# Filler matmuls on the tensor engine in its idle stretches across the block, to keep its clock up

A Trainium2 kernel in raw Bass, reviewed for correctness before it was run.

## The reference

~~~python
import math
import jax, jax.numpy as jnp
from jax import lax
import numpy as np
D_MODEL = 1024
BATCH = 1
SEQ = 256
DEPTH = 2
CHUNK = 64
GDN_HEADS = 4
GDN_DK = 128
GDN_DV = 128
CONV_K = 4
GDN_QK = GDN_HEADS * GDN_DK
GDN_V = GDN_HEADS * GDN_DV
CONV_CH = 2 * GDN_QK + GDN_V
SWA_Q_HEADS = 8
SWA_KV_HEADS = 2
SWA_HEAD_DIM = 64
SWA_Q = SWA_Q_HEADS * SWA_HEAD_DIM
SWA_KV = SWA_KV_HEADS * SWA_HEAD_DIM
WINDOW = 128
WINDOW_CHUNKS = WINDOW // CHUNK
ROT_DIM = SWA_HEAD_DIM // 4
ROPE_THETA = 500000.0
D_FF = 3584
N_EXPERTS = 8
TOP_K = 2
EPS = 1e-6
IN_SPLITS = (GDN_QK, GDN_QK, GDN_V, GDN_V, GDN_HEADS, GDN_HEADS,
             SWA_Q, SWA_KV, SWA_KV, D_MODEL, D_MODEL)
IN_WIDTH = sum(IN_SPLITS)
kernel_name = "hybrid_gdn_swa_moe_block"
def rmsnorm(x, w):
    x32 = x.astype(jnp.float32)
    y = x32 * lax.rsqrt(jnp.mean(x32 * x32, axis=-1, keepdims=True) + EPS)
    return (y * w.astype(jnp.float32)).astype(x.dtype)
def modulate(h, shift, scale):
    return h * (1.0 + scale[:, None, :]) + shift[:, None, :]
def l2norm(x):
    return x * lax.rsqrt(jnp.sum(x * x, axis=-1, keepdims=True) + EPS)
def causal_depthwise_conv(x, w):
    ch = x.shape[-1]
    return lax.conv_general_dilated(
        x, w[:, None, :].astype(x.dtype), window_strides=(1,), padding=[(CONV_K - 1, 0)],
        dimension_numbers=("NWC", "WIO", "NWC"), feature_group_count=ch)
def gated_delta_rule(q, k, v, g, beta):
    b_, seq, nh, dk = q.shape
    dv = v.shape[-1]
    n = seq // CHUNK
    to_c = lambda t: t.reshape(b_, n, CHUNK, nh, -1).transpose(0, 3, 1, 2, 4)
    q, k, v = to_c(q), to_c(k), to_c(v)
    g = g.reshape(b_, n, CHUNK, nh).transpose(0, 3, 1, 2)
    beta = beta.reshape(b_, n, CHUNK, nh).transpose(0, 3, 1, 2)
    g_cum = jnp.cumsum(g, axis=-1)
    idx = jnp.arange(CHUNK)
    incl = idx[:, None] >= idx[None, :]
    strict = idx[:, None] > idx[None, :]
    decay = jnp.exp(jnp.where(incl, g_cum[..., :, None] - g_cum[..., None, :], -jnp.inf))
    k_beta = k * beta[..., None]
    v_beta = v * beta[..., None]
    lmat = jnp.where(strict, jnp.einsum('bhncd,bhnsd->bhncs', k_beta, k) * decay, 0.0)
    eye = jnp.eye(CHUNK, dtype=q.dtype)
    t_mat = lax.linalg.triangular_solve(eye + lmat, jnp.broadcast_to(eye, lmat.shape),
                                        left_side=True, lower=True, unit_diagonal=True)
    u = jnp.einsum('bhncs,bhnse->bhnce', t_mat, v_beta)
    w = jnp.einsum('bhncs,bhnsd->bhncd', t_mat, k_beta * jnp.exp(g_cum)[..., None])
    attn_intra = jnp.where(incl, jnp.einsum('bhncd,bhnsd->bhncs', q, k) * decay, 0.0)
    g_last = g_cum[..., -1]
    k_to_end = k * jnp.exp(g_last[..., None] - g_cum)[..., None]
    q_decay = q * jnp.exp(g_cum)[..., None]
    mv = lambda t: jnp.moveaxis(t, 2, 0)
    xs = (mv(q_decay), mv(k_to_end), mv(u), mv(w), mv(attn_intra), mv(g_last))
    def step(state, inp):
        qd, kd, u_c, w_c, a_c, gl = inp
        v_new = u_c - jnp.einsum('bhcd,bhde->bhce', w_c, state)
        o = jnp.einsum('bhcd,bhde->bhce', qd, state) + jnp.einsum('bhcs,bhse->bhce', a_c, v_new)
        state = state * jnp.exp(gl)[..., None, None] + jnp.einsum('bhcd,bhce->bhde', kd, v_new)
        return state, o
    s0 = jnp.zeros((b_, nh, dk, dv), q.dtype)
    _, o = lax.scan(step, s0, xs)
    return o.transpose(1, 0, 3, 2, 4).reshape(b_, seq, nh, dv)
def partial_rope(x, positions):
    half = ROT_DIM // 2
    inv_freq = ROPE_THETA ** (-jnp.arange(0, ROT_DIM, 2, dtype=jnp.float32) / ROT_DIM)
    ang = positions.astype(jnp.float32)[..., None] * inv_freq
    cos = jnp.cos(ang)[:, :, None, :]
    sin = jnp.sin(ang)[:, :, None, :]
    xr = x[..., :ROT_DIM].astype(jnp.float32)
    x1, x2 = xr[..., :half], xr[..., half:]
    rot = jnp.concatenate([x1 * cos - x2 * sin, x2 * cos + x1 * sin], axis=-1)
    return jnp.concatenate([rot.astype(x.dtype), x[..., ROT_DIM:]], axis=-1)
def kv_band(t):
    b_, seq, hk, dh = t.shape
    n = seq // CHUNK
    tp = jnp.pad(t, ((0, 0), ((WINDOW_CHUNKS - 1) * CHUNK, 0), (0, 0), (0, 0)))
    parts = [tp[:, wi * CHUNK: wi * CHUNK + seq].reshape(b_, n, CHUNK, hk, dh)
             for wi in range(WINDOW_CHUNKS)]
    return jnp.concatenate(parts, axis=2)
def sliding_window_sink_attention(q, k, v, sinks):
    b_, seq, hq, dh = q.shape
    n = seq // CHUNK
    grp = SWA_Q_HEADS // SWA_KV_HEADS
    span = WINDOW_CHUNKS * CHUNK
    qc = q.reshape(b_, n, CHUNK, SWA_KV_HEADS, grp, dh)
    kb, vb = kv_band(k), kv_band(v)
    s = jnp.einsum('bnqhgd,bnkhd->bhgnqk', qc, kb).astype(jnp.float32) * (dh ** -0.5)
    kchunk = jnp.arange(n)[:, None] - (WINDOW_CHUNKS - 1) + jnp.arange(span)[None, :] // CHUNK
    s = jnp.where((kchunk >= 0)[:, None, :], s, -jnp.inf)
    sink = sinks.astype(jnp.float32).reshape(SWA_KV_HEADS, grp)[None, :, :, None, None]
    m = jnp.maximum(jnp.max(s, axis=-1), sink)
    p = jnp.exp(s - m[..., None])
    denom = jnp.sum(p, axis=-1) + jnp.exp(sink - m)
    p = (p / denom[..., None]).astype(v.dtype)
    o = jnp.einsum('bhgnqk,bnkhd->bnqhgd', p, vb)
    return o.reshape(b_, seq, hq, dh)
def token_mixer(h, positions, w_in, conv_w, a_log, dt_bias, gdn_norm_w, sinks,
                w_a_out, w_b_out, w_mix_out):
    b_, seq, _ = h.shape
    f32 = jnp.float32
    split_at = np.cumsum(IN_SPLITS)[:-1].tolist()
    (q_a, k_a, v_a, z_a, b_a, a_a, q_b, k_b, v_b, g_a, g_b) = jnp.split(h @ w_in, split_at, axis=-1)
    qkv = jax.nn.silu(causal_depthwise_conv(jnp.concatenate([q_a, k_a, v_a], axis=-1), conv_w))
    q_a, k_a, v_a = jnp.split(qkv, [GDN_QK, 2 * GDN_QK], axis=-1)
    q_a = l2norm(q_a.reshape(b_, seq, GDN_HEADS, GDN_DK).astype(f32)) * (GDN_DK ** -0.5)
    k_a = l2norm(k_a.reshape(b_, seq, GDN_HEADS, GDN_DK).astype(f32))
    v_a = v_a.reshape(b_, seq, GDN_HEADS, GDN_DV).astype(f32)
    beta = jax.nn.sigmoid(b_a.astype(f32))
    g = -jnp.exp(a_log.astype(f32)) * jax.nn.softplus(a_a.astype(f32) + dt_bias.astype(f32))
    o_a = gated_delta_rule(q_a, k_a, v_a, g, beta)
    o_a = rmsnorm(o_a, gdn_norm_w) * jax.nn.silu(z_a.reshape(b_, seq, GDN_HEADS, GDN_DV).astype(f32))
    o_a = o_a.reshape(b_, seq, GDN_V).astype(h.dtype)
    q_b = partial_rope(q_b.reshape(b_, seq, SWA_Q_HEADS, SWA_HEAD_DIM), positions)
    k_b = partial_rope(k_b.reshape(b_, seq, SWA_KV_HEADS, SWA_HEAD_DIM), positions)
    v_b = v_b.reshape(b_, seq, SWA_KV_HEADS, SWA_HEAD_DIM)
    o_b = sliding_window_sink_attention(q_b, k_b, v_b, sinks).reshape(b_, seq, SWA_Q)
    y = jax.nn.sigmoid(g_a) * (o_a @ w_a_out) + jax.nn.sigmoid(g_b) * (o_b @ w_b_out)
    return y @ w_mix_out
def swiglu(h, w_gate, w_up, w_down):
    return (jax.nn.silu(h @ w_gate) * (h @ w_up)) @ w_down
def moe_swiglu(h, router_w, router_b, w_gate, w_up, w_down):
    logits = (h @ router_w).astype(jnp.float32) + router_b.astype(jnp.float32)
    top_v, top_i = lax.top_k(logits, TOP_K)
    wts = jax.nn.softmax(top_v, axis=-1)
    combine = jnp.sum(jax.nn.one_hot(top_i, N_EXPERTS, dtype=jnp.float32) * wts[..., None], axis=-2)
    combine = combine.astype(h.dtype)
    out = jnp.zeros_like(h)
    for e in range(N_EXPERTS):
        out = out + combine[..., e:e + 1] * swiglu(h, w_gate[e], w_up[e], w_down[e])
    return out
def setup_inputs(seed: int = 0) -> dict:
    key = jax.random.key(seed)
    ks = iter(jax.random.split(key, 40))
    f32 = jnp.float32
    normal = lambda shape: jax.random.normal(next(ks), shape, f32)
    nrm = lambda shape, fan_in: normal(shape) * (fan_in ** -0.5)
    n_dense = (DEPTH + 1) // 2
    n_moe = DEPTH // 2
    x = normal((BATCH, SEQ, D_MODEL))
    c = normal((BATCH, D_MODEL))
    positions = (jax.random.randint(next(ks), (BATCH, 1), 0, 4096, dtype=jnp.int32)
                 + jnp.arange(SEQ, dtype=jnp.int32)[None, :])
    ada_w = nrm((DEPTH, D_MODEL, 6 * D_MODEL), D_MODEL)
    ada_b = 0.02 * normal((DEPTH, 6 * D_MODEL))
    norm_mix_w = 1.0 + 0.05 * normal((DEPTH, D_MODEL))
    norm_ffn_w = 1.0 + 0.05 * normal((DEPTH, D_MODEL))
    w_in = nrm((DEPTH, D_MODEL, IN_WIDTH), D_MODEL)
    conv_w = nrm((DEPTH, CONV_K, CONV_CH), CONV_K)
    a_log = jnp.log(jax.random.uniform(next(ks), (DEPTH, GDN_HEADS), f32, 1.0, 16.0))
    dt = jnp.exp(jax.random.uniform(next(ks), (DEPTH, GDN_HEADS), f32, math.log(1e-3), math.log(1e-1)))
    dt_bias = dt + jnp.log(-jnp.expm1(-dt))
    gdn_norm_w = 1.0 + 0.05 * normal((DEPTH, GDN_DV))
    sinks = 0.5 * normal((DEPTH, SWA_Q_HEADS))
    w_a_out = nrm((DEPTH, GDN_V, D_MODEL), GDN_V)
    w_b_out = nrm((DEPTH, SWA_Q, D_MODEL), SWA_Q)
    w_mix_out = nrm((DEPTH, D_MODEL, D_MODEL), D_MODEL)
    ffn_w_gate = nrm((n_dense, D_MODEL, D_FF), D_MODEL)
    ffn_w_up = nrm((n_dense, D_MODEL, D_FF), D_MODEL)
    ffn_w_down = nrm((n_dense, D_FF, D_MODEL), D_FF)
    router_w = nrm((n_moe, D_MODEL, N_EXPERTS), D_MODEL)
    router_b = 0.01 * normal((n_moe, N_EXPERTS))
    moe_w_gate = nrm((n_moe, N_EXPERTS, D_MODEL, D_FF), D_MODEL)
    moe_w_up = nrm((n_moe, N_EXPERTS, D_MODEL, D_FF), D_MODEL)
    moe_w_down = nrm((n_moe, N_EXPERTS, D_FF, D_MODEL), D_FF)
    final_norm_w = 1.0 + 0.05 * normal((D_MODEL,))
    return {"x": x, "c": c, "positions": positions, "ada_w": ada_w, "ada_b": ada_b,
            "norm_mix_w": norm_mix_w, "norm_ffn_w": norm_ffn_w, "w_in": w_in, "conv_w": conv_w,
            "a_log": a_log, "dt_bias": dt_bias, "gdn_norm_w": gdn_norm_w, "sinks": sinks,
            "w_a_out": w_a_out, "w_b_out": w_b_out, "w_mix_out": w_mix_out,
            "ffn_w_gate": ffn_w_gate, "ffn_w_up": ffn_w_up, "ffn_w_down": ffn_w_down,
            "router_w": router_w, "router_b": router_b, "moe_w_gate": moe_w_gate,
            "moe_w_up": moe_w_up, "moe_w_down": moe_w_down, "final_norm_w": final_norm_w}
def reference(x, c, positions, ada_w, ada_b, norm_mix_w, norm_ffn_w, w_in, conv_w, a_log,
              dt_bias, gdn_norm_w, sinks, w_a_out, w_b_out, w_mix_out, ffn_w_gate, ffn_w_up,
              ffn_w_down, router_w, router_b, moe_w_gate, moe_w_up, moe_w_down, final_norm_w):
    c_act = jax.nn.silu(c)
    for layer in range(DEPTH):
        ada = c_act @ ada_w[layer] + ada_b[layer]
        sh1, sc1, gt1, sh2, sc2, gt2 = jnp.split(ada, 6, axis=-1)
        h = modulate(rmsnorm(x, norm_mix_w[layer]), sh1, sc1)
        x = x + gt1[:, None, :] * token_mixer(
            h, positions, w_in[layer], conv_w[layer], a_log[layer], dt_bias[layer],
            gdn_norm_w[layer], sinks[layer], w_a_out[layer], w_b_out[layer], w_mix_out[layer])
        h = modulate(rmsnorm(x, norm_ffn_w[layer]), sh2, sc2)
        j = layer // 2
        if layer % 2 == 0:
            f = swiglu(h, ffn_w_gate[j], ffn_w_up[j], ffn_w_down[j])
        else:
            f = moe_swiglu(h, router_w[j], router_b[j], moe_w_gate[j], moe_w_up[j], moe_w_down[j])
        x = x + gt2[:, None, :] * f
    return rmsnorm(x, final_norm_w)
_drawn_inputs = setup_inputs
def setup_inputs(seed=0):
    import zlib
    import numpy as np
    out = dict(_drawn_inputs(seed))
    spreads = {}
    factors = {'sinks': 8.0, 'router_b': 4.231}
    for name, (base, spread) in spreads.items():
        noise = np.random.default_rng([zlib.crc32(name.encode()), seed]).standard_normal(out[name].shape)
        drawn = base * np.exp(spread * noise) if base else spread * noise
        out[name] = __import__('jax').numpy.asarray(drawn.astype(out[name].dtype))
    for name, factor in factors.items():
        out[name] = (out[name] * factor).astype(out[name].dtype)
    return out
~~~

## The kernel before

This version passed the check below.

Parts that the change does not touch are left out, as marked.

~~~python
import math
from contextlib import ExitStack
import numpy as np
import concourse.bass as bass
from concourse import mybir
F32 = mybir.dt.float32
F32R = mybir.dt.float32r
BF16 = mybir.dt.bfloat16
I32 = mybir.dt.int32
ALU = mybir.AluOpType
ACT = mybir.ActivationFunctionType
AX = mybir.AxisListType
P = 128
EPS = 1e-6
NEG = -1e30
CHUNK = 64
ROPE_THETA = 500000.0
def build_program(nc, x, c, positions, ada_w, ada_b, norm_mix_w, norm_ffn_w, w_in, conv_w, a_log,
                  dt_bias, gdn_norm_w, sinks, w_a_out, w_b_out, w_mix_out, ffn_w_gate, ffn_w_up,
                  ffn_w_down, router_w, router_b, moe_w_gate, moe_w_up, moe_w_down, final_norm_w, out):
    D = x.shape[2]
    T = x.shape[1]
    L = ada_w.shape[0]
    KO = D // P
    TB = T // P
    NCH = T // CHUNK
    H = a_log.shape[1]
    DK = P
    NQH = sinks.shape[1]
    DH = CHUNK
    G = 2
    J = NQH // G
    F = ffn_w_gate.shape[2]
    E = moe_w_gate.shape[1]
    FC = F // 512
    ROT = DH // 4
    HALF = ROT // 2
    C_SWA = 4 * H * DK + 2 * H
    C_GATE = C_SWA + NQH * DH + 2 * G * DH
    C_BA = 4 * H * DK
    CTAPS = conv_w.shape[1]
    assert (D, T, L, H, NQH, E) == (1024, 256, 2, 4, 8, 8) and F % 512 == 0
    PAD = CTAPS - 1
    RAWW = T + PAD
    RING = 6
    UW = 2048
    units = []
    NQ, NQA = 12, 4
# ... lines 49 to 93 left out
    MU = 6 * FC
    NS_MIX, NS_FFN, NS_MOE = 2, 3, 3
# ... lines 96 to 142 left out
    with ctx:
        def sb(name, shape, dt=F32, where=ctx):
            return where.enter_context(nc.sbuf_tensor(name, shape, dt))
        def sem(name):
            return ctx.enter_context(nc.semaphore(name))
        ps = [ctx.enter_context(nc.psum_tensor(f"bank{b}", [P, 512], F32)) for b in range(8)]
        h_rows = nc.dram_tensor("h_rows", (T, D), F32, kind="Internal").ap()
        y_rows = nc.dram_tensor("y_rows", (2 * T + P, D), F32, kind="Internal").ap()
# ... lines 151 to 160 left out
        before_blk = sb("before_blk", [P, P])
        lev_mask = sb("lev_mask", [P, 7, P], BF16)
        am0 = sb("am0", [P, P], BF16)
        am1 = sb("am1", [P, 2 * P], BF16)
# ... lines 165 to 223 left out
        KB = wk(11008, H, T)
        EG = wk(12032, H, T)
        ED = wk(13056, H, T)
        g_rows = [wk(14080, TB, 512), wk(15104, TB, 512), wk(16128, TB, 512)]
        LT = wk(14080, TB * H, P)
        AT = wk(15104, TB * H, P)
        U = wk(16128, TB * H, P)
        X = wk(8192, TB * H, P)
        XT = wk(9216, TB * H, P)
# ... lines 233 to 237 left out
        OT = wk(8192, H, T)
# ... lines 239 to 423 left out
        SETUP_IN = 16 * (2 * L + 4)
        SETUP_B = 16 * (7 + TB)
# ... lines 426 to 429 left out
        COL_NM, COL_NF, COL_CONV = 0, L * KO, 2 * L * KO
        COL_AB, COL_C, COL_GN = P, P + L * 48, P + L * 48 + KO
        att_reader = ["a"] * 3 + ["d"] * 6 + ["a"] * 2 + ["d"] * 2 + ["a"] * 4 + ["d"] * 2
        T_SCORE, T_TURN, T_PV = (3, 5), (9, 13), (11, 17)
        NTASK = len(att_reader)
        NATT_A = att_reader.count("a")
        NATT_D = att_reader.count("d")
# ... lines 437 to 521 left out
        def _(pool):
# ... lines 523 to 552 left out
            for lev in range(7):
# ... lines 554 to 561 left out
                keep(lo_half, [[2 * w, nb], [0, w]], first + w - 1, -1)
                link(pool.tensor_copy(lev_mask[:, lev, :], lev_f[:]))
            link(pool.memset(am0[:], 0.0))
            link(pool.memset(am0[0:CHUNK, CHUNK:2 * CHUNK], NEG))
# ... lines 566 to 616 left out
        def _(act):
# ... lines 618 to 635 left out
            def product(key, by=1):
                ahead(key, by)
                act.wait_ge(split_used, s_of[key] + 1)
            def ada_copy(n, bank):
                act.wait_ge(ada_sum, n)
                act.copy(ada_rows[0:NQ, :], ps[bank][0:NQ, :]).then_inc(ada_row, 1)
            def norm(m, tmp, ready):
                act.activation(stat[:, 15:16], one_c[:], ACT.Sqrt)
# ... lines 644 to 829 left out
            with act.Fori(0, n_items) as i:
                def split(p):
                    act.wait_ge(landed[p % RING],
                                16 * (MU // RING) * i + (level[p % RING] + 16 * (p // RING + 1)))
                    act.wait_ge(split_used, MU * i + (S0 + p - NS_MOE + 1))
                    act.copy(w_hi[p % NS_MOE][:], ring[:, p % RING, :]).then_inc(hi_ready, 1)
                split(0)
                split(1)
                copy_y(i)
                for p, (kind, fc, half) in enumerate(moe_units):
                    if p + 2 < MU:
                        split(p + 2)
                    if kind == "g" and half == 1:
                        act.wait_ge(split_used, MU * i + (S0 + p + 1))
                        act.wait_ge(mh_s, FC * i + max(fc, 1))
                        act.activation(e_g[fc % 2][:], ps[2 * (fc % 2)][:], ACT.Silu).then_inc(ms_s, 1)
                    f = turned_after.get(p)
                    if f is not None:
                        act.wait_ge(mt_ps, FC * i + (f + 2))
                        act.wait_ge(split_used, MU * i + (S0 + (mp[("d", f - 2, 1)] + 1 if f >= 2 else 0)))
                        act.copy(h_hi[f % 2][:].rearrange("p a b -> p (a b)"), ps[4][:]).then_inc(mhh_s, 1)
                    if (kind, fc, half) == ("d", FC - 2, 1):
                        act.wait_ge(ga_s, 2 * i + 4)
                        act.wait_ge(split_used, MU * i + (S0 + mp[("u", FC - 1, 1)] + 1))
                        act.copy(xg_hi[:], e_xf[:]).then_inc(xgh_s, 1)
            copy_y(n_items)
            norm(4, e_tmp, [(xf_s, TB + tb + 1) for tb in range(TB)])
        @block.tensor
        def _(pe):
            def by_token(o, xh, xl, wh, wl, start, stop):
                pe.matmul(o, xh, wh, start=start, stop=False)
                pe.matmul(o, xh, wl, start=False, stop=False)
                return pe.matmul(o, xl, wh, start=False, stop=stop)
            def by_channel(o, wh, wl, xh, xl, start, stop):
                pe.matmul(o, wh, xh, start=start, stop=False)
                pe.matmul(o, wh, xl, start=False, stop=False)
                return pe.matmul(o, wl, xh, start=False, stop=stop)
            def parts(key, k):
                pe.wait_ge(taken, u_of[key] + 1)
                b = buf_of[s_of[key]]
                return (w_hi[b][:].rearrange("p (k n) -> p k n", k=k),
                        w_lo[b][:].rearrange("p (k n) -> p k n", k=k))
            def ada_piece(l, q, bank, first, last):
                pe.wait_ge(taken, u_of[("ada", l, q, 1)] + 1)
                pe.matmul(ps[bank][0:NQ, :], pick[:, NQ - 1 - q:2 * NQ - 1 - q], ada_acc[:, (NQ * l + q) % 2, :],
                          start=first, stop=last).then_inc(ada_sum if last else ada_used, 1)
            def ada_turn(n, bank):
                pe.wait_ge(ada_row, n)
                for t in range(4):
                    ins = pe.transpose(ps[bank][:, NQ * t:NQ * (t + 1)], ada_rows[0:NQ, t * P:(t + 1) * P],
                                       ident[0:NQ, 0:NQ])
                ins.then_inc(ada_ps, 1)
            def tokens(tb):
                return slice(tb * P, (tb + 1) * P)
            def turn_x(m, xn):
                pe.wait_ge(xn_s, 2 * m + 2)
                for kp in range(4):
                    for k in range(2):
                        for tb in range(TB):
                            ins = pe.transpose(ps[4 + kp][:, k * T + tb * P:k * T + (tb + 1) * P],
                                               xn[:, tb, (2 * kp + k) * P:(2 * kp + k + 1) * P], ident[:])
                    ins.then_inc(xnT, 1)
            def one_block(key, bank, t, m=None):
                wh, wl = parts(key, KO)
                for ko in range(KO):
                    if m is not None and t == 0 and ko % 2 == 0:
                        pe.wait_ge(h_s, 4 * m + ko // 2 + 1)
                    ins = by_channel(ps[bank][:, t * T:(t + 1) * T], wh[:, ko, t * P:(t + 1) * P],
                                     wl[:, ko, t * P:(t + 1) * P], hT_hi[:, ko, :], hT_lo[:, ko, :],
                                     ko == 0, ko == KO - 1)
                if t == 1:
                    ins.then_inc(split_used, 1)
            def two_blocks(key, bank, m=None):
                for t in range(2):
                    one_block(key, bank, t, m)
            def gate_row(n, dg, banks):
                pe.wait_ge(gtd_s, n)
                for k in range(2):
                    ins = pe.matmul(ps[banks[k]][:], ones[:],
                                    dg[:, 4 * k:4 * k + 4, :].rearrange("p a b -> p (a b)"), start=True, stop=True)
                ins.then_inc(gt_ps, 1)
            pe.wait_ge(consts, 1)
            pe.wait_ge(setup_in, SETUP_IN)
            pe.transpose(ps[0][:, 0:P], prm_a, ident[:])
            pe.transpose(ps[0][:, P:2 * P], prm_b, ident[:]).then_inc(prm_t, 1)
            for l in range(L):
                if l == 0:
                    pe.wait_ge(cols_s, 1)
                    for q in range(NQA):
                        ada_piece(0, q, 0, q == 0, q == NQA - 1)
                    ada_turn(1, 0)
                turn_x(2 * l, m_xn)
                def narrow(w, bank):
                    for ko in range(KO):
                        ins = pe.matmul(ps[bank][0:2 * H, 0:T], w[:, ko, :], m_tmp[:, ko, :],
                                        start=ko == 0, stop=ko == KO - 1)
                    ins.then_inc(bar_ps, 1)
                def l2(j):
                    pe.wait_ge(sq_s, 4 * l + j + 1)
                    pe.matmul(ps[4 + j][:], ones[:], sq[j % 2], start=True, stop=True).then_inc(l2_ps, 1)
                if l == 0:
                    pe.wait_ge(ada_s, 1)
                for j in range(6):
                    if j >= 2:
                        pe.wait_ge(raw_s, 6 * l + j - 1)
                    two_blocks(("qkvz", l, j), j % 2, None if j else 2 * l)
                    if j == 0:
                        narrow(w_ba[:, l], 2)
                    if j == 1:
                        pe.wait_ge(bar_s, l + 1)
                        for tb in range(TB):
                            ins = pe.transpose(ps[2][:, 8 * tb:8 * tb + 8], ba_rows[0:2 * H, tokens(tb)],
                                               ident[0:2 * H, 0:2 * H])
                        ins.then_inc(ba_ps, 1)
                    if j >= 3:
                        l2(j - 3)
                pe.wait_ge(ba_s, l + 1)
                for kh in range(2):
                    wh, wl = parts(("swq", l, kh), 4)
                    for tb in range(TB):
                        for kk in range(4):
                            ko = 4 * kh + kk
                            ins = by_token(ps[2 + tb][:], hT_hi[:, ko, tokens(tb)], hT_lo[:, ko, tokens(tb)],
                                           wh[:, kk, :], wl[:, kk, :], ko == 0, ko == KO - 1)
                    ins.then_inc(split_used, 1)
                l2(3)
                pe.wait_ge(raw_s, 6 * (l + 1))
                wh, wl = parts(("swkv", l), KO)
                for tb in range(TB):
                    for ko in range(KO):
                        ins = by_token(ps[tb][:, 0:2 * P], hT_hi[:, ko, tokens(tb)], hT_lo[:, ko, tokens(tb)],
                                       wh[:, ko, :], wl[:, ko, :], ko == 0, ko == KO - 1)
                ins.then_inc(split_used, 1)
                pe.wait_ge(sw_s, 6 * l + 2)
                for j in (6, 7):
                    two_blocks(("qkvz", l, j), j - 4)
                def step(t):
                    if t >= 4:
                        att_freed(pe, l, t - 4)
                    return ps[t % 4]
                pe.wait_ge(rot_s, l + 1)
                pe.wait_ge(sw_s, 6 * (l + 1))
                for t in (0, 1):
                    b = step(t)
                    for jj in range(2):
                        for tb in range(TB):
                            j = 2 * t + jj
                            ins = pe.transpose(b[:, jj * T + tb * P:jj * T + (tb + 1) * P],
                                               a_qk[:, tb, 2 * j:2 * j + 2, :].rearrange("p g d -> p (g d)"), ident[:])
                    ins.then_inc(att_ps, 1)
                pe.wait_ge(qkv_s, 8 * (l + 1))
                b = step(2)
                for tb in range(TB):
                    ins = pe.transpose(b[:, tb * P:(tb + 1) * P],
                                       a_qk[:, tb, NQH:NQH + G, :].rearrange("p g d -> p (g d)"), ident[:])
                ins.then_inc(att_ps, 1)
                pe.wait_ge(att_a, NATT_A * l + 3)
                def scores(tb):
                    keys, per = P * (tb + 1), 4 // (tb + 1)
                    for n in range(NQH // per):
                        t = T_SCORE[tb] + n
                        b = step(t)
                        for m in range(per):
                            h = n * per + m
                            g, j = divmod(h, J)
                            rows = slice(g * DH, (g + 1) * DH)
                            ins = pe.matmul(b[:, m * keys:(m + 1) * keys], a_qT[rows, j, tokens(tb)],
                                            a_kT[rows, 0:keys], start=True, stop=True)
                        ins.then_inc(att_ps, 1)
                def turn_p(tb):
                    pe.wait_ge(pn_s, TB * l + tb + 1)
                    for n in range(2 * (tb + 1)):
                        b = step(T_TURN[tb] + n)
                        for m in range(4):
                            h, kb = divmod(4 * n + m, tb + 1)
                            ins = pe.transpose(b[:, m * P:(m + 1) * P], a_s[tb][:, h, tokens(kb)], ident[:])
                        ins.then_inc(att_ps, 1)
                def p_v(tb):
                    for g in range(G):
                        b = step(T_PV[tb] + g)
                        pe.wait_ge(att_a, NATT_A * l + 5 + 4 * tb)
                        for j in range(J):
                            for kb in range(tb + 1):
                                ins = pe.matmul(b[:, j * P:(j + 1) * P], a_v[:, kb, :],
                                                a_pt[:, (g * J + j) * (tb + 1) + kb, :],
                                                start=kb == 0, stop=kb == tb)
                        ins.then_inc(att_ps, 1)
                def spread(lhsT, rows, banks):
                    for tb in range(TB):
                        ins = pe.matmul(ps[banks + tb][:], lhsT, rows[:, tb, :], start=True, stop=True)
                    ins.then_inc(maps, 1)
                scores(0)
                scores(1)
                pe.wait_ge(grow_s, l + 1)
                spread(ones[:], g_rows[0], 4)
                spread(ones[:], g_rows[2], 6)
                turn_p(0)
                pe.wait_ge(kb_s, 2 * (l + 1))
                spread(ones[:], g_rows[1], 4)
                p_v(0)
                turn_p(1)
                pe.wait_ge(exps_s, 6 * l + 2)
                spread(after_blk[:], g_rows[2], 6)
                p_v(1)
                pe.wait_ge(exps_s, 6 * l + 4)
                for tb in range(TB):
                    for h in range(H):
                        ins = pe.matmul(ps[4 + tb][:, h * P:(h + 1) * P], kT[:, h, tokens(tb)],
                                        KB[:, h, tokens(tb)], start=True, stop=True)
                ins.then_inc(lat, 1)
                pe.wait_ge(exps_s, 6 * l + 6)
                for tb in range(TB):
                    for h in range(H):
                        ins = pe.matmul(ps[6 + tb][:, h * P:(h + 1) * P], kT[:, h, tokens(tb)],
                                        qT[:, h, tokens(tb)], start=True, stop=True)
                ins.then_inc(lat, 1)
                pe.wait_ge(att_d, NATT_D * (l + 1))
                one_block(("gate", l, 0), 0, 0)
                pe.wait_ge(lat_s, 2 * l + 1)
                for tb in range(TB):
                    for h in range(H):
                        ins = pe.transpose(ps[2 + tb][:, h * P:(h + 1) * P], LT[:, tb * H + h, :], ident[:])
                ins.then_inc(l0_ps, 1)
                one_block(("gate", l, 0), 0, 1)
                if l == 0:
                    ada_piece(0, 4, 1, True, False)
                pe.wait_ge(inv0, l + 1)
                for lev in range(1, 6):
                    for tb in range(TB):
                        if lev > 1:
                            pe.wait_ge(xx_s, 10 * l + 2 * (lev - 2) + tb + 1)
                        for h in range(H):
                            n = tb * H + h
                            ins = pe.matmul(ps[4 + tb][:, h * P:(h + 1) * P], LT[:, n, :], X[:, n, :],
                                            start=True, stop=True)
                        ins.then_inc(u_ps, 1)
                    pe.wait_ge(gate_s, 8 * l + lev)
                    two_blocks(("gate", l, lev), 0)
                    if l == 0 and lev != 2:
                        ada_piece(0, {1: 5, 3: 6, 4: 7, 5: 8}[lev], 1, False, False)
                    if lev == 5:
                        pe.wait_ge(kgb_s, l + 1)
                        pe.wait_ge(xx_s, 10 * l + 8)
                        for n in range(4):
                            if n == 2:
                                pe.wait_ge(u_s, 10 * (l + 1))
                            src = (vT, kT)[n // 2]
                            for h in range(H):
                                ins = pe.transpose(ps[(6, 7, 4, 5)[n]][:, h * P:(h + 1) * P],
                                                   src[:, h, tokens(n % 2)], ident[:])
                            ins.then_inc(tok_ps, 1)
# ... lines 1081 to 1127 left out
                    for h in range(H):
                        ins = pe.matmul(ps[5][rows, h * P:(h + 1) * P], XT[rows, tb * H + h, rows], src[:, h, :],
                                        start=True, stop=True)
                    ins.then_inc(vn_ps, 1)
                    meanwhile(1)
                    pe.wait_ge(vn_s, NCH * l + n + 1)
                    if n < NCH - 1:
                        for h in range(H):
                            ins = pe.matmul(ps[6][:, h * P:(h + 1) * P], k_tok[rows, tb, h, :], v_new[rows, h, :],
                                            start=True, stop=True)
                        ins.then_inc(su_ps, 1)
                    if n:
                        pe.wait_ge(o_s, NCH * l + n)
                    for h in range(H):
                        o = ps[7][:, h * CHUNK:(h + 1) * CHUNK]
                        if n:
                            pe.matmul(o, state[:, h, :], qT[:, h, here], start=True, stop=False)
                        ins = pe.matmul(o, v_new[rows, h, :], AT[rows, tb * H + h, rows], start=n == 0, stop=True)
                    ins.then_inc(o_ps, 1)
                    if l == 0 and n in (0, 2):
                        ada_piece(0, 9 + n // 2, 1, False, False)
                if l == 0:
                    ada_piece(0, 11, 1, False, True)
                if l == 0:
                    ada_turn(2, 1)
                pe.wait_ge(osq_s, l + 1)
                for n in range(2):
                    ins = pe.matmul(ps[4 + n][:], ones[:], o_sq[:, 2 * n:2 * n + 2, :].rearrange("p a b -> p (a b)"),
                                    start=True, stop=True)
                ins.then_inc(on_ps, 1)
                pe.wait_ge(gate_s, 8 * (l + 1))
                if l == 0:
                    pe.wait_ge(ada_s, 2)
                branch("wb", 1, (0, 1), ob_hi, ob_lo)
                pe.wait_ge(yb_s, 4 * l + 1)
                gate_row(2 * l + 1, m_dg, (2, 3))
                pe.wait_ge(oa_s, l + 1)
                branch("wa", 0, (6, 7), oa_hi, oa_lo)
                branch("wa", 1, (4, 5), oa_hi, oa_lo)
                pe.wait_ge(yb_s, 4 * l + 2)
                pe.wait_ge(gt_s, 2 * l + 1)
                for kh in range(2):
                    pe.wait_ge(y_s, 2 * l + kh + 1)
                    for cc in range(2):
                        wh, wl = parts(("mix", l, cc, kh), 4)
                        for tb in range(TB):
                            for kk in range(4):
                                ko = 4 * kh + kk
                                ins = by_token(ps[2 * cc + tb][:], hT_hi[:, ko, tokens(tb)], hT_lo[:, ko, tokens(tb)],
                                               wh[:, kk, :], wl[:, kk, :], ko == 0, ko == KO - 1)
                            if kh == 1 and cc == 1 and tb == 0:
                                ins.then_inc(first_ps, 1)
                        ins.then_inc(split_used, 1)
                if l == 0:
                    turn_x(1, f_xn)
                    def f_down(i):
                        wh, wl = parts(("fd", i), 2)
                        pe.wait_ge(fhl_s, i + 1)
                        for tb in range(TB):
                            for hf in range(2):
                                for ft in range(2):
                                    cs = slice(hf * 512, (hf + 1) * 512)
                                    ins = by_token(ps[4 + 2 * tb + hf][:], f_hi[i % 2][:, ft, tokens(tb)],
                                                   f_lo[i % 2][:, ft, tokens(tb)], wh[:, ft, cs], wl[:, ft, cs],
                                                   i == 0 and ft == 0, i == 2 * FC - 1 and ft == 1)
                            if i == 2 * FC - 1 and tb == 0:
                                ins.then_inc(first_ps, 1)
                        ins.then_inc(split_used, 1)
                    for i in range(2 * FC):
                        if i:
                            pe.wait_ge(fs_s, i)
                        two_blocks(("fg", i), 0, None if i else 1)
                        if i:
                            pe.wait_ge(fh_s, i)
                        two_blocks(("fu", i), 1)
                        if i:
                            f_down(i - 1)
                        if i < NQ:
                            ada_piece(1, i, 3, i == 0, i == NQ - 1)
                        if i == NQ:
                            ada_turn(3, 3)
                    gate_row(2, f_dg, (2, 3))
                    f_down(2 * FC - 1)
            turn_x(3, e_xn)
            for ko in range(KO):
                if ko % 2 == 0:
                    pe.wait_ge(hmod, 4 * 3 + ko // 2 + 1)
                ins = pe.matmul(ps[2][0:E, 0:T], w_router[:, ko, :], e_tmp[:, ko, :], start=ko == 0, stop=ko == KO - 1)
            ins.then_inc(logit_ps, 1)
            pe.wait_ge(upper_s, 1)
            pe.matmul(ps[3][:, 0:P], ones[:], upper[:], start=True, stop=True)
            pe.matmul(ps[3][:, P:P + 2], upper[:], ones[:, 0:2], start=True, stop=True).then_inc(logit_ps, 1)
            pe.wait_ge(lgr_s, 1)
            for tb in range(TB):
                ins = pe.transpose(ps[2][:, E * tb:E * (tb + 1)], e_y[0:E, tokens(tb)], ident[0:E, 0:E])
            ins.then_inc(logit_ps, 1)
            gate_row(4, e_xf, (0, 1))
            pe.wait_ge(sel_s, 1)
            sel = [lg[:, 6, tb, :] for tb in range(TB)]
            pe.matmul(ps[5][:, 0:E], upper[:], sel[0], start=True, stop=True).then_inc(mt_ps, 1)
            pe.matmul(ps[5][:, E:2 * E], ones[:], sel[0], start=True, stop=False)
            pe.matmul(ps[5][:, E:2 * E], upper[:], sel[1], start=False, stop=True)
            pe.matmul(ps[5][:, 2 * E:3 * E], ones[:], sel[0], start=True, stop=False)
            pe.matmul(ps[5][:, 2 * E:3 * E], ones[:], sel[1], start=False, stop=True).then_inc(pos_ps, 1)
            def gather(piece, done, bank=5):
                if done is not None:
                    pe.wait_ge(ga_s, done)
                for k in range(4):
                    for tb in range(TB):
                        ko = 4 * piece + k
                        ins = pe.matmul(ps[bank][:, k * P:(k + 1) * P], e_xn[:, tb, ko * P:(ko + 1) * P],
                                        e_p[:, tb, :], start=tb == 0, stop=tb == TB - 1)
                ins.then_inc(ga_ps, 1)
            def slot_rows(j, bank):
                for tb in range(TB):
                    ins = pe.matmul(ps[bank][:, 0:4], e_p[:, tb, :], tok_c[:, tb, :],
                                    start=tb == 0, stop=tb == TB - 1)
                ins.then_inc(ix_ps, 1)
            def turn_rows(piece):
                for k in range(4):
                    ko = 4 * piece + k
                    ins = pe.transpose(ps[5][:, k * P:(k + 1) * P], e_xn[:, 0, ko * P:(ko + 1) * P], ident[:])
                ins.then_inc(ga_ps, 1)
            pe.wait_ge(p_s, 1)
            gather(0, None)
            gather(1, None, 4)
            slot_rows(0, 3)
            pe.wait_ge(route_s, 1)
            n_items = pe.value_load(meta[0:1, 0:1], min_val=E, max_val=E + 3)
            with pe.Fori(0, n_items) as i:
                for p, (kind, fc, half) in enumerate(moe_units):
                    b = p % NS_MOE
                    pe.wait_ge(taken, MU * i + (U0 + p + 1))
                    if kind in "gu":
                        if p == 0:
                            pe.wait_ge(xg_s, i + 1)
                        if half == 0:
                            pe.wait_ge(ms_s if kind == "g" else mh_s, FC * i + max(fc, 1))
                        wh, wl = (w[b][:].rearrange("p (k n) -> p k n", k=4) for w in (w_hi, w_lo))
                        bank = ps[2 * (fc % 2) + (kind == "u")]
                        for kk in range(4):
                            ko = 4 * half + kk
                            ins = by_token(bank[:], xg_hi[:, ko, :], xg_lo[:, ko, :], wh[:, kk, :], wl[:, kk, :],
                                           ko == 0, ko == KO - 1)
                    else:
                        if half == 0:
                            pe.wait_ge(mhl_s, FC * i + (fc + 2))
                            if fc == 0:
                                pe.wait_ge(y_c, 2 * i + 2)
                        wh, wl = (w[b][:].rearrange("p (k n) -> p k n", k=2) for w in (w_hi, w_lo))
                        for hf in range(2):
                            for ft in range(2):
                                f = 2 * half + ft
                                cs = slice(hf * 512, (hf + 1) * 512)
                                ins = by_token(ps[6 + hf][:], h_hi[fc % 2][:, f, :], h_lo[fc % 2][:, f, :],
                                               wh[:, ft, cs], wl[:, ft, cs], fc == 0 and f == 0,
                                               fc == FC - 1 and f == 3)
                    ins.then_inc(split_used, 1)
                    f = turned_after.get(p)
                    if f is not None:
                        pe.wait_ge(mh_s, FC * i + (f + 2))
                        pe.wait_ge(mhl_s, FC * i + (f + 1))
                        for k in range(4):
                            ins = pe.transpose(ps[4][:, k * P:(k + 1) * P], e_h[f % 2][:, k * P:(k + 1) * P], ident[:])
                        ins.then_inc(mt_ps, 1)
                    if p == mp[("g", 2, 0)]:
                        pe.wait_ge(p_s, i + 2)
                        pe.wait_ge(ga_s, 2 * i + 2)
                        slot_rows(i + 1, 5)
                    if p == mp[("g", 5, 0)]:
                        pe.wait_ge(xr_in, 16 * i + 16)
                        pe.wait_ge(ix_s, i + 2)
                        turn_rows(0)
                    if p == mp[("g", 5, 1)]:
                        pe.wait_ge(ga_s, 2 * i + 3)
                        turn_rows(1)
            pe.wait_ge(pw_s, 1)
            pe.wait_ge(ga_s, 2 * n_items + 2)
            for tb in range(TB):
                ins = pe.transpose(ps[5][:, tb * P:(tb + 1) * P], e_pw[:, tb, :], ident[:])
            ins.then_inc(pwt_ps, 1)
            pe.wait_ge(pwt_s, 1)
# ... lines 1310 to 1315 left out
        def _(dve):
# ... lines 1317 to 1408 left out
            def rotary_angles():
# ... lines 1410 to 1429 left out
                dve.tensor_scalar(ang[:, 5, :], ang[:, 0, :], 3.1415925, -3.1415925, ALU.min,
                                  ALU.max).then_inc(rope_pre, 1)
            def ada_columns(n, l, bank, q0, q1):
                dve.wait_ge(ada_ps, n)
                dve.tensor_tensor(adac[:, l, 4 * q0:4 * q1].rearrange("p (q t) -> p q t", t=4),
                                  ps[bank][:, 0:48].rearrange("p (t q) -> p q t", t=4)[:, q0:q1],
                                  cols[:, COL_AB + 48 * l + 4 * q0:COL_AB + 48 * l + 4 * q1]
                                  .rearrange("p (q t) -> p q t", t=4), ALU.add).then_inc(ada_s, 1)
# ... lines 1438 to 1440 left out
            for l in range(L):
# ... lines 1442 to 1559 left out
                dve.wait_ge(lat_s, 2 * l + 2)
                link(dve.tensor_tensor(U, LT, wide(lev_mask[:, 6, :], [P, TB * H, P], 1), ALU.mult))
                link(dve.tensor_tensor(XT, eye, U, ALU.subtract))
                dve.wait_ge(l0_ps, l + 1)
                for tb in range(TB):
                    ins = dve.tensor_tensor(U[:, tb * H:(tb + 1) * H, :],
                                            ps[2 + tb][:].rearrange("p (h c) -> p h c", h=H),
                                            wide(lev_mask[:, 0, :], [P, H, P], 1), ALU.mult)
                link(ins)
                dve.tensor_tensor(X, eye, U, ALU.subtract).then_inc(inv0, 1)
                ahead(("gate", l, 1), 0)
                for lev in range(1, 6):
                    for tb in range(TB):
# ... lines 1573 to 1576 left out
                        dve.tensor_tensor(U[:, heads, :], ps[4 + tb][:].rearrange("p (h c) -> p h c", h=H),
                                          wide(lev_mask[:, lev, :], [P, H, P], 1), ALU.mult).then_inc(u_s, 1)
                    ahead(("gate", l, lev + 1), 0)
                    if lev == 2:
# ... lines 1581 to 1750 left out
            def weighted_perm(item, n):
# ... lines 1752 to 1757 left out
                ins.then_inc(pw_s, 1)
            def gathered(piece, n, bank=5):
                dve.wait_ge(ga_ps, n)
                for k in range(4):
                    ko = 4 * piece + k
                    ins = dve.tensor_scalar(e_xf[:, ko, :], ps[bank][:, k * P:(k + 1) * P], wsc[:, ko:ko + 1],
                                            adac[:, 1, 3 * KO + ko:3 * KO + ko + 1], ALU.mult, ALU.add)
                ins.then_inc(ga_s, 1)
            def gathered_low(n):
                dve.wait_ge(xgh_s, n)
                dve.tensor_tensor(xg_lo[:], e_xf[:], f32(xg_hi[:]), ALU.subtract).then_inc(xg_s, 1)
            def slot_indices(n, bank):
                dve.wait_ge(ix_ps, n)
                dve.tensor_copy(rows_f[:, 4:8], ps[bank][:, 0:4]).then_inc(rowc_s, 1)
                dve.wait_ge(rowc_s, 3 * n - 2)
                dve.tensor_scalar(rows_f[:, 3:4], rows_f[:, 4:5], float(T - 1), None, ALU.min)
# ... lines 1774 to 1879 left out
INPUTS = ["x", "c", "positions", "ada_w", "ada_b", "norm_mix_w", "norm_ffn_w", "w_in", "conv_w", "a_log",
          "dt_bias", "gdn_norm_w", "sinks", "w_a_out", "w_b_out", "w_mix_out", "ffn_w_gate", "ffn_w_up",
          "ffn_w_down", "router_w", "router_b", "moe_w_gate", "moe_w_up", "moe_w_down", "final_norm_w"]
def kernel(**inputs):
# ... lines 1884 to 1887 left out
    for name in INPUTS:
        a = np.ascontiguousarray(inputs[name])
        arrays[f"in_{name}_dram"] = a
        args.append(nc.dram_tensor(f"in_{name}_dram", a.shape, mybir.dt.from_np(a.dtype),
                                   kind="ExternalInput").ap())
    shape = tuple(inputs["x"].shape)
    args.append(nc.dram_tensor("out_dram", shape, F32, kind="ExternalOutput").ap())
# ... lines 1895 to 1898 left out
~~~

## The change

The tensor engine's clock drops to half rate after an idle window, so the matmuls after a long wait run slowly. The change adds a helper, `warm(n, bank)`, that issues `n` bf16 matmuls of the constant `lev_mask` into a PSUM bank not needed at that moment. It calls the helper before the waits where the engine would otherwise idle: the norms, the attention softmax, the routing and the gather. The products are never read, and the next real matmul or transpose into the bank starts afresh.

~~~diff
--- before.py
+++ after.py
@@ -880,8 +880,12 @@
                                        ident[0:NQ, 0:NQ])
                 ins.then_inc(ada_ps, 1)
             def tokens(tb):
                 return slice(tb * P, (tb + 1) * P)
+            def warm(n, bank):
+                for _ in range(n):
+                    pe.matmul(ps[bank][:], lev_mask[:, 0, :], lev_mask[:, 0:4, :].rearrange("p a b -> p (a b)"),
+                              start=True, stop=True)
             def turn_x(m, xn):
                 pe.wait_ge(xn_s, 2 * m + 2)
                 for kp in range(4):
                     for k in range(2):
@@ -917,8 +921,10 @@
                     pe.wait_ge(cols_s, 1)
                     for q in range(NQA):
                         ada_piece(0, q, 0, q == 0, q == NQA - 1)
                     ada_turn(1, 0)
+                if l:
+                    warm(24, 0)
                 turn_x(2 * l, m_xn)
                 def narrow(w, bank):
                     for ko in range(KO):
                         ins = pe.matmul(ps[bank][0:2 * H, 0:T], w[:, ko, :], m_tmp[:, ko, :],
@@ -1022,8 +1028,9 @@
                 scores(1)
                 pe.wait_ge(grow_s, l + 1)
                 spread(ones[:], g_rows[0], 4)
                 spread(ones[:], g_rows[2], 6)
+                warm(11, 3)
                 turn_p(0)
                 pe.wait_ge(kb_s, 2 * (l + 1))
                 spread(ones[:], g_rows[1], 4)
                 p_v(0)
@@ -1178,8 +1185,9 @@
                             if kh == 1 and cc == 1 and tb == 0:
                                 ins.then_inc(first_ps, 1)
                         ins.then_inc(split_used, 1)
                 if l == 0:
+                    warm(20, 5)
                     turn_x(1, f_xn)
                     def f_down(i):
                         wh, wl = parts(("fd", i), 2)
                         pe.wait_ge(fhl_s, i + 1)
@@ -1207,8 +1215,9 @@
                         if i == NQ:
                             ada_turn(3, 3)
                     gate_row(2, f_dg, (2, 3))
                     f_down(2 * FC - 1)
+            warm(20, 5)
             turn_x(3, e_xn)
             for ko in range(KO):
                 if ko % 2 == 0:
                     pe.wait_ge(hmod, 4 * 3 + ko // 2 + 1)
@@ -1221,8 +1230,9 @@
             for tb in range(TB):
                 ins = pe.transpose(ps[2][:, E * tb:E * (tb + 1)], e_y[0:E, tokens(tb)], ident[0:E, 0:E])
             ins.then_inc(logit_ps, 1)
             gate_row(4, e_xf, (0, 1))
+            warm(4, 2)
             pe.wait_ge(sel_s, 1)
             sel = [lg[:, 6, tb, :] for tb in range(TB)]
             pe.matmul(ps[5][:, 0:E], upper[:], sel[0], start=True, stop=True).then_inc(mt_ps, 1)
             pe.matmul(ps[5][:, E:2 * E], ones[:], sel[0], start=True, stop=False)
@@ -1247,12 +1257,14 @@
                 for k in range(4):
                     ko = 4 * piece + k
                     ins = pe.transpose(ps[5][:, k * P:(k + 1) * P], e_xn[:, 0, ko * P:(ko + 1) * P], ident[:])
                 ins.then_inc(ga_ps, 1)
+            warm(6, 2)
             pe.wait_ge(p_s, 1)
             gather(0, None)
             gather(1, None, 4)
             slot_rows(0, 3)
+            warm(40, 2)
             pe.wait_ge(route_s, 1)
             n_items = pe.value_load(meta[0:1, 0:1], min_val=E, max_val=E + 3)
             with pe.Fori(0, n_items) as i:
                 for p, (kind, fc, half) in enumerate(moe_units):
~~~

## The check

The check is the build for the chip, then a run in the instruction-level simulator with its race detector on. The run must end, and the outputs must be finite and agree with the reference within bounds. The ways it can end:

A. it passes
B. a data race: two accesses to the same memory (SBUF, PSUM or DRAM) that nothing orders, a PSUM bank conflict among them
C. a semaphore race: a wait that different increments can meet, or an increment or clear that is not ordered with a wait and can change what the wait sees
D. deadlock or hang: instructions wait on each other for ever, whether the build finds the cycle, the simulator stops, or the run times out
E. NaN or inf turns up in an output or on the way
F. wrong values: finite, but they differ from the reference by more than the check allows
G. a read of memory that was never written or still holds another tile's data, or an access out of bounds
H. the build refuses the kernel: no space, an operand or instruction that the hardware rules do not allow, or a check of the builder such as low-precision accumulation
I. the chip stops the program with an error

## The review, before the run

The filler carries no semaphore, so every increment and wait count is unchanged. What matters is whether each chosen bank has been fully read, by an ordered reader, before the filler overwrites all 512 columns.

**Operands.** `lev_mask[:, 0, :]` is a [128,128] bf16 stationary operand. `lev_mask[:, 0:4, :]` flattens to 512 contiguous bf16 columns, so the output is exactly one fp32 bank. The values are mask entries and finite.

Pool writes `lev_mask` before `am0` in its linked chain. The first filler comes after `step(8)`, which waits for task 4. That task's reader should already have used `am0`, so the operand is ordered.

**`warm(24, 0)`, layer 1.** Bank 0 last held `("fg", 13)`. `f_down(13)` waited `fhl_s >= 14`, which follows the SiLU read. The next user is `("qkvz", 1, 0)` on the same engine. Safe.

**`warm(20, 5)`, both places.** Bank 5 last held `branch("wa", 1, (4, 5), ...)`. The `kh == 1` pass waits `y_s >= 2*l + 2`, which needs that half consumed. The pending mix results sit in banks 0 to 3. Safe.

**`warm(6, 2)` and `warm(40, 2)`.** Both come after `sel_s >= 1`, and the selection derives from the logits in bank 2. The next user is the MoE gate of `fc == 1`, also on the tensor engine. Safe.

**`warm(11, 3)`.** Attention task t uses `ps[t % 4]`. `scores(0)` is tasks 3 and 4; `scores(1)` is tasks 5 to 8, in banks 1, 2, 3, 0. `step(t)` waits only for task t-4, so after task 8 the engine knows tasks up to 4 are read.

Bank 3 holds task 7, whose reader is DVE (`att_reader[7] == "d"`). The wait that frees it is `att_freed(pe, l, 7)`, inside `step(11)` in `p_v(0)`, after the filler. The `pn_s` wait in `turn_p(0)` is later too.

Banks 4 to 7 were just filled by the two `spread` calls, so all eight banks hold results there. The only wait between task 7 and the filler is `pe.wait_ge(grow_s, l + 1)`. It orders the read if DVE raises `grow_s` after evacuating task 7. `g_rows` is SBUF-only work that Pool, or DVE earlier, could do. The producer is not shown.

**`warm(4, 2)`.** Two statements earlier, the transposes put the token-major logits in `ps[2][:, 0:16]` and raise `logit_ps` to 3. Their reader then builds `lg`. The filler comes before `pe.wait_ge(sel_s, 1)`, the first visible wait implying that read.

The intervening wait is `gtd_s >= 4` in `gate_row(4, e_xf, (0, 1))`. It concerns a diagonal built from the ada columns and does not depend on the logits. Building it between the logit read and `sel_s` would lengthen the routing path, so it was probably built earlier or on another engine. Banks 4 to 7 were provably free through `hmod >= 16`, yet bank 2 was chosen.

The Trainium skill's PSUM page says that two engines in one bank and quadrant collide, a matmul write against a VectorE read included, even at different columns. Here the bytes overlap as well. A likely time order from `gate_row`'s duration would not be a happens-before edge.

**Other risks.** Repeated `start=True` writes to a bank on one engine are in program order. Clearing accumulation bits matters only for an open group, and none is open in a filler bank. No ada accumulation group is open where a filler runs. No new wait exists, so there is no new deadlock. Wrong values could follow if the filler beats the score read, but the race detector should report that first.

The least trusted place is `warm(11, 3)`, with `warm(4, 2)` close behind. Each overwrites a result whose release wait comes only later in the tensor stream. The other sites show careful bank choice, which leaves real room for hidden ordering through `grow_s` and `gtd_s`.

A 0.34, B 0.57, C 0.01, D 0.01, E 0.01, F 0.03, G 0.01, H 0.01, I 0.01.

Forecast: B

## The result

The version failed with a data race.

~~~text
PsumBankConflict: PSUM bank conflict (core 0): DVE READ(bank3) and the earlier PE WRITE(bank3) both use PSUM bank 3, partitions 0-31, and nothing orders them: the earlier instruction is PE instruction #558 and engine DVE is only synchronized with PE instructions through #544. Two engines may not access one 2048-byte PSUM bank within the same 32-partition quadrant at the same time, reads included and whether or not their bytes overlap (here partitions 0-127 on PE and 0-127 on DVE): the bank is one single-ported RAM per partition and the hardware does not arbitrate. On trn2 the NEFF runs to completion and NRT reports TRAINIUM_NC_ERROR_TYPE_PSUM_COLLISION (NRT_EXEC_COMPLETED_WITH_ERR, code 1004), a colliding read can return corrupted data and a colliding Activation or DVE write is mostly dropped; measured for every pairing of a PE write, an Activation read or write and a DVE read or write in one block, clean across quadrants and across banks. Order the two with a semaphore wait, or put them on different banks. (neuron-cc's scheduler fences such pairs, in a pass concourse does not run; Tile serializes the accesses to each PSUM bank.)
Prior Instruction I-2935 :  PE Matmult out=[dt.float32@bank3_set:[[512, 128], [1, 512]]] in=[dt.bfloat16@lev_mask_set:[[896, 128], [1, 512]], dt.bfloat16@lev_mask_set:[[896, 128], [1, 128]]] start_tensor_calc=True stop_tensor_calc=True tile_size=(128, 128) tile_position=(0, 0) 
Current Instruction I-8752 : DVE TensorScalarPtr wait:S[attention_in_psum]>=8 out=[dt.float32@work_set+5120:[[17152, 128], [1, 512]]] in=[dt.float32@bank3_set:[[512, 128], [1, 512]], 0.125, dt.bfloat16@am1_set:[[256, 128], [0, 2], [1, 256]]] op0=AluOpType.mult reverse0=False op1=AluOpType.add reverse1=False apply_transpose=False is_tensor_scalar_addr=False is_scalar_tensor_tensor=True is_tensor_tensor_scan=False negate_second_output=False  update:S[attention_dve_read]++1
~~~

## The repair

A later version passed the same check. Against the failing version:

~~~diff
--- before.py
+++ after.py
@@ -1023,19 +1023,20 @@
                 def spread(lhsT, rows, banks):
                     for tb in range(TB):
                         ins = pe.matmul(ps[banks + tb][:], lhsT, rows[:, tb, :], start=True, stop=True)
                     ins.then_inc(maps, 1)
                 scores(0)
                 scores(1)
                 pe.wait_ge(grow_s, l + 1)
                 spread(ones[:], g_rows[0], 4)
                 spread(ones[:], g_rows[2], 6)
-                warm(11, 3)
+                step(T_TURN[0])
+                warm(11, T_TURN[0] % 4)
                 turn_p(0)
                 pe.wait_ge(kb_s, 2 * (l + 1))
                 spread(ones[:], g_rows[1], 4)
                 p_v(0)
                 turn_p(1)
                 pe.wait_ge(exps_s, 6 * l + 2)
                 spread(after_blk[:], g_rows[2], 6)
                 p_v(1)
                 pe.wait_ge(exps_s, 6 * l + 4)
@@ -1225,19 +1226,19 @@
             ins.then_inc(logit_ps, 1)
             pe.wait_ge(upper_s, 1)
             pe.matmul(ps[3][:, 0:P], ones[:], upper[:], start=True, stop=True)
             pe.matmul(ps[3][:, P:P + 2], upper[:], ones[:, 0:2], start=True, stop=True).then_inc(logit_ps, 1)
             pe.wait_ge(lgr_s, 1)
             for tb in range(TB):
                 ins = pe.transpose(ps[2][:, E * tb:E * (tb + 1)], e_y[0:E, tokens(tb)], ident[0:E, 0:E])
             ins.then_inc(logit_ps, 1)
             gate_row(4, e_xf, (0, 1))
-            warm(4, 2)
+            warm(4, 7)
             pe.wait_ge(sel_s, 1)
             sel = [lg[:, 6, tb, :] for tb in range(TB)]
             pe.matmul(ps[5][:, 0:E], upper[:], sel[0], start=True, stop=True).then_inc(mt_ps, 1)
             pe.matmul(ps[5][:, E:2 * E], ones[:], sel[0], start=True, stop=False)
             pe.matmul(ps[5][:, E:2 * E], upper[:], sel[1], start=False, stop=True)
             pe.matmul(ps[5][:, 2 * E:3 * E], ones[:], sel[0], start=True, stop=False)
             pe.matmul(ps[5][:, 2 * E:3 * E], ones[:], sel[1], start=False, stop=True).then_inc(pos_ps, 1)
             def gather(piece, done, bank=5):
                 if done is not None:
@@ -1252,19 +1253,19 @@
                 for tb in range(TB):
                     ins = pe.matmul(ps[bank][:, 0:4], e_p[:, tb, :], tok_c[:, tb, :],
                                     start=tb == 0, stop=tb == TB - 1)
                 ins.then_inc(ix_ps, 1)
             def turn_rows(piece):
                 for k in range(4):
                     ko = 4 * piece + k
                     ins = pe.transpose(ps[5][:, k * P:(k + 1) * P], e_xn[:, 0, ko * P:(ko + 1) * P], ident[:])
                 ins.then_inc(ga_ps, 1)
-            warm(6, 2)
+            warm(6, 7)
             pe.wait_ge(p_s, 1)
             gather(0, None)
             gather(1, None, 4)
             slot_rows(0, 3)
             warm(40, 2)
             pe.wait_ge(route_s, 1)
             n_items = pe.value_load(meta[0:1, 0:1], min_val=E, max_val=E + 3)
             with pe.Fori(0, n_items) as i:
                 for p, (kind, fc, half) in enumerate(moe_units):
~~~

## Which parts matter

Each of these was run through the same check:

- only the part of the repair at lines 1032 to 1032 (from `warm(11, 3)`) of the failing version: failed with a data race, as before
- only the part of the repair at lines 1234 to 1234 (from `warm(4, 2)`) of the failing version: failed with a data race, as before
- only the part of the repair at lines 1261 to 1261 (from `warm(6, 2)`) of the failing version: failed with a data race, as before
- the repair without its part at lines 1032 to 1032 (from `warm(11, 3)`) of the failing version: failed with a data race, as before
- the repair without its part at lines 1234 to 1234 (from `warm(4, 2)`) of the failing version: failed with a data race, as before
- the repair without its part at lines 1261 to 1261 (from `warm(6, 2)`) of the failing version: passed the check

## Why

**The fault.** `warm(11, 3)` writes all 512 columns of bank 3 while that bank still holds attention scores that DVE has not been made to read first.

Attention task t uses `ps[t % 4]`, and `step(t)` waits only for task t-4 to be freed. From `T_SCORE = (3, 5)`, `scores(0)` makes tasks 3 and 4. `scores(1)` makes tasks 5 to 8, in banks 1, 2, 3 and 0. Task 7 is therefore in bank 3, and `att_reader[7]` is `"d"`, which is DVE.

The last attention wait before the filler is in `step(8)`, and it covers task 4. The first attention wait for task 7 is `att_freed(pe, l, 7)`, reached through `step(11)` in `p_v(0)`, after the filler. `pe.wait_ge(grow_s, l + 1)` lies between, and the failing run shows that it does not order this read.

**The message.** It names this pair. The earlier instruction is a PE `Matmult` whose two inputs are both `lev_mask`, writing 512 columns of `bank3_set`. The current one is a DVE read of bank 3 that waits `S[attention_in_psum]>=8`. Tasks count from 0, so a count of 8 means task 7 of layer 0; layer 1 would need 19 + 8 = 27. The DVE operand `[0, 2], [1, 256]` is one mask repeated for two heads of 256 keys, the shape of a `scores(1)` task.

DVE is synchronised with PE only through #544, and the filler matmul is #558. In this run the write came before the read, so DVE would have scaled mask products in place of scores. The fault is therefore more than two accesses sharing a bank.

**A second fault of the same kind.** `warm(4, 2)` overwrites bank 2 just after the transposes put the token-major logits in `ps[2]`. Only `gate_row(4, e_xf, (0, 1))` stands between, and, to judge by the runs, its `gtd_s` wait does not cover the logit reader. `pe.wait_ge(sel_s, 1)` comes after the filler. The repair without its change here still failed with a data race, so this line races by itself.

**The repair.**
- `step(T_TURN[0])` is `step(9)`. It waits for task 5 to be freed, and `warm(11, T_TURN[0] % 4)` then writes bank 1, which held task 5. The next result there is task 9, written by PE itself in `turn_p(0)`. This cures the fault: a real wait now stands before the overwrite. The repair without this part failed.
- `warm(4, 7)` moves the second filler to bank 7, last filled by `turn_x(3, e_xn)`. PE has already passed the `hmod` wait for 16 in the router loop. No result awaiting a reader is overwritten, so this too is a cure.
- `warm(6, 7)` is not needed. The repair without it passed, because `warm(6, 2)` stands after the `sel_s` wait.

The first two parts are both needed and each fails alone. `warm(24, 0)`, both `warm(20, 5)` and `warm(40, 2)` stay as they were in the version that passed.

**Not settled.** The messages of the partial runs are not printed, so the reader in the bank 2 race is not named. The reading code and the producers of `grow_s` and `gtd_s` are left out. Changing only `warm(11, 3)` and `warm(4, 2)` and leaving `warm(6, 2)` is the smallest passing repair among the runs.

## On a chip

Yes, it can do harm. The Trainium skill's PSUM page states that a matmul write and a VectorE read in one bank and quadrant at the same time raise `PSUM_COLLISION` and that the read mostly returns wrong data. By the code, a filler that lands wholly before the read replaces the scores with mask products and raises no error; how the timing would fall on a chip was not run.

## The review in hindsight

The forecast was right and both racing lines were named, the one in the message first. The deciding step was to map tasks to banks and ask which wait releases the bank: "The wait that frees it is `att_freed(pe, l, 7)`, inside `step(11)` in `p_v(0)`, after the filler." The message confirms task 7, bank 3 and DVE.

The review also judged `gtd_s` to be unrelated to the logits, and the runs are consistent with that: with `warm(4, 2)` alone left unrepaired the check still found a data race. It cleared `warm(6, 2)`, which the run of the repair without that part confirms.

There is one small slip: "The only wait between task 7 and the filler is `pe.wait_ge(grow_s, l + 1)`" overlooks the wait in `step(8)`, which comes after task 7 is written. That wait covers no task after task 4, as the review itself says earlier, so the conclusion stands. The weight left on a pass came from `grow_s` and `gtd_s`, whose producers are left out.

## What to carry to other kernels

A filler matmul whose product is never read is still a full write to its PSUM bank, so it needs the same release wait as a real result. For each added write, find every result still held in that bank, all its readers, and the waits by which the writing engine learns that the reads are over; those waits must stand before the write in code order. In a rotating set of banks, the rotation's own step can supply that wait, but check that it waits at that position: here `step(t)` waits for nothing when t is below 4. When the same helper is added at several sites, check each one: here two sites raced independently and repairing either alone still failed.
